# A change to a kernel

A Trainium2 kernel in raw Bass. Each change is traced through the code before it is run; then its result is given, and at the end why.

## The inputs

From the reference program:

~~~python
D_MODEL = 1024
BATCH = 1
SEQ = 256
DEPTH = 2
CTX_LEN = 256
GRID_W = 64
GLA_HEADS = 4
GLA_KEY = D_MODEL // 2
GLA_VAL = D_MODEL
GLA_DK = GLA_KEY // GLA_HEADS
GLA_DV = GLA_VAL // GLA_HEADS
GLA_GATE_RANK = 16
GLA_TAU = 16.0
GLA_CHUNK = 64
MLA_HEADS = D_MODEL // 128
MLA_Q_RANK = 3 * D_MODEL // 8
MLA_KV_RANK = D_MODEL // 4
MLA_NOPE = 128
MLA_ROPE = 64
MLA_V = 128
MLA_SCALE = (MLA_NOPE + MLA_ROPE) ** -0.5
ROPE_F = MLA_ROPE // 4
ROPE_BASE = 10000.0
Q_BLOCK = 128
CONV_CH = D_MODEL
CONV_WIDTH = 31
D_FF = 128 * ((8 * D_MODEL // 3 + 127) // 128)
FFN_CONV_WIDTH = 3
DN_ALPHA = (2.0 * DEPTH) ** 0.25
DN_BETA = (8.0 * DEPTH) ** -0.25
NORM_EPS = 1e-6
IN_SPLITS = (GLA_KEY, GLA_KEY, GLA_VAL, GLA_VAL, GLA_GATE_RANK, GLA_GATE_RANK,
             MLA_Q_RANK, MLA_KV_RANK, MLA_ROPE, 2 * CONV_CH, 3 * D_MODEL)
N_IN = sum(IN_SPLITS)
N_MIXERS = 4
HEAD_DIM = 64
N_HEADS = D_MODEL // HEAD_DIM
ROT_DIM = HEAD_DIM // 4
ROPE_THETA = 500000.0
N_HEADS_DIL = 8
def setup_inputs(seed=0):
    out = dict(first_inputs(seed))
    for name, value in second_inputs(seed + 1).items():
        if name != "x":
            out[name + "_2"] = value
    return out
def setup_inputs(seed=0):
    import zlib
    import numpy as np
    out = dict(_drawn_inputs(seed))
    spreads = {}
    factors = {'ctx': 7.696,
     'c_ctx': 4.781,
     'b_ada': 5.178,
     'b_in': 8.0,
     'gla_wa_f': 8.0,
     'gla_ba_f': 8.0,
     'gla_wa_b': 8.0,
     'gla_ba_b': 8.0,
     'gla_norm_g': 8.0,
     'mla_q_norm': 8.0,
     'mla_kv_norm': 8.0,
     'mla_wuq': 8.0,
     'mla_wukv': 3.214,
     'mla_wo': 2.933,
     'conv_db': 8.0,
     'conv_ln_g': 8.0,
     'conv_ln_b': 8.0,
     'ffn_db': 8.0,
     'g_ple_2': 7.563}
    for name, (base, spread) in spreads.items():
        noise = np.random.default_rng([zlib.crc32(name.encode()), seed]).standard_normal(out[name].shape)
        drawn = base * np.exp(spread * noise) if base else spread * noise
        out[name] = __import__('jax').numpy.asarray(drawn.astype(out[name].dtype))
    for name, factor in factors.items():
        out[name] = (out[name] * factor).astype(out[name].dtype)
    return out
~~~

## The kernel

This version passes the check below. Parts that the changes do not touch are left out, as marked.

~~~python
import math
from contextlib import ExitStack
import numpy as np
import concourse.bass as bass
from concourse import mybir
F32 = mybir.dt.float32
F32R = mybir.dt.float32r
U8 = mybir.dt.uint8
I32 = mybir.dt.int32
ALU = mybir.AluOpType
ACT = mybir.ActivationFunctionType
AX = mybir.AxisListType.X
P = 128
D = 1024
KD = D // P
# ... lines 16 to 18 left out
RING = 3
# ... lines 20 to 38 left out
def shape_constants():
    i = np.arange(P)
    cols, at = ([], []), {}
    def add(name, m, late=0):
        at[name] = (late, sum(c.shape[1] for c in cols[late]), m.shape[1])
# ... lines 44 to 67 left out
    masks = []
    for s in LEVELS:
        same = (i[:, None] // (2 * s)) == (i[None, :] // (2 * s))
        late = (i // s) % 2 == 1
        masks += [same & ~late[:, None] & late[None, :], same & late[:, None] & ~late[None, :]]
# ... lines 73 to 83 left out
    return (np.concatenate(cols[0], 1), np.concatenate(cols[1], 1),
            np.concatenate(masks, 1).astype(np.float32), at)
def vector_rows(a):
# ... lines 87 to 89 left out
    for l in range(2):
# ... lines 91 to 96 left out
        out.append((f"bkr{l}", b[C_KR:C_KR + 64].rearrange("(r p) -> r p", p=64)))
        for name, key in (("ada", "b_ada"), ("baf", "gla_ba_f"), ("bab", "gla_ba_b"), ("gn", "gla_norm_g"),
# ... lines 99 to 107 left out
class Plan:
    def __init__(self):
# ... lines 110 to 112 left out
        self.strand, self.pool, self.turn = "gemm", None, {}
        self.on("gemm", *range(BANKS))
        self.first, self.count, self.chunk0 = {}, {}, {}
        self.units, self.unit_at, self.split_after = [], {}, {}
        self.narrow, self.narrow_done, self.narrow_first, self.narrow_after = [], [], {}, {}
    def on(self, strand, *pool):
        self.strand, self.pool = strand, pool
        self.turn.setdefault(pool, 0)
# ... lines 121 to 124 left out
    def place(self, t):
        self.signals[self.strand] += 1
        b = self.pool[self.turn[self.pool] % len(self.pool)]
        self.turn[self.pool] += 1
        self.used[b] += 1
        self.tile_at[t], self.tile_bank[t], self.tile_use[t] = (self.strand, self.signals[self.strand]), b, self.used[b]
    def tiles(self, name, n):
        self.reserve(name, n)
        for j in range(n):
            self.place(self.first[name] + j)
    def gemm(self, name, chunks, split=lambda i: False, after=lambda j: None, done=0, total=0):
        if not done:
            self.reserve(name, total or sum(ends for _, ends in chunks))
            self.chunk0[name] = len(self.chunk_at)
# ... lines 139 to 157 left out
    def narrow_gemm(self, name, chunks, tiles_of):
        self.narrow_first[name] = len(self.narrow)
        self.reserve(name, sum(sum(ends) for _, ends in chunks))
        self.chunk0[name], t = len(self.chunk_at), self.first[name]
# ... lines 162 to 182 left out
def build(nc, a, consts, late_consts, masks, const_at, out):
# ... lines 184 to 186 left out
    def new(name, shape, at, dt=F32):
        size = (int(np.prod(shape[1:])) * (1 if dt == U8 else 4) + 63) // 64 * 64
        assert at + size <= limit, (name, at + size - limit)
        return nc.alloc_sbuf_tensor_at(name, list(shape), dt, offset=at), at + size
# ... lines 191 to 197 left out
    groups, where, r0 = [], {}, 0
    for name, ap in rows:
        where[name] = r0
        n, did = ap.shape[0], 0
        while did < n:
            k = min(n - did, P - r0 % P)
            groups.append((name, did, k, r0))
            did, r0 = did + k, r0 + k
    NG = (r0 + P - 1) // P
    X, AH, AL, WH, WL, b_at = area(
        base, ("resid", [P, KD, 512]), ("operand_a_hi", [P, KD, 512], F32R), ("operand_a_lo", [P, KD, 512], F32R),
        ("weights_hi", [P, 2, KD, P], F32R), ("weights_lo", [P, 2, KD, P], F32R))
    AF, _ = area(base + KD * 2048, ("operand_a", [P, KD, 512]))
    B, g_at = area(b_at, ("operand_b", [P, KD, 512]))
    G, at = area(g_at, ("merged", [P, KD, 512]))
    RAW, CN, MK, VEC, MOD, CT, SC, RSC, GR, ST, TA, td_at = area(
        at, ("wring", [P, RING, CHUNK]), ("consts", [P, consts.shape[1]]), ("level_masks", [P, masks.shape[1]], U8),
        ("vectors", [P, NG * P]), ("mod", [P, 2, 48, 2]), ("c_cols", [P, 2, KD]), ("silu_c", [P, KD, 2]), ("row_scale", [P, 4]),
        ("gate_rank", [P, 512]), ("stats", [P, 2, 4]), ("tmp_act", [P, 4, 512]))
    TD, t_at = area(td_at, ("tmp_dve", [P, 4, 512]))
    UP, s_at = area(t_at, ("ffn_up", [P, 4, 2, SEQ + 2]))
    WA, BV, _ = area(t_at, ("gate_w", [P, 1024]), ("v_bias", [P, D]))
    SS, _ = area(t_at, ("gla_state", [P, 2, 4, DV]))
    PB, PT, _ = area(t_at, ("probs", [P, 2, 512]), ("probs_t", [P, 2, 512]))
    VS, _ = area(b_at, ("vector_rows", [P, NG, P]))
    AR, _ = area(td_at - 8192 - 64 - 2048, ("mod_rows", [P, 4, P]))
    XT, _ = area(g_at, ("token_rows", [P, 4, D]))
    V, _ = area(g_at, ("gla_v", [P, 4, D]))
    Q, K, CF, CB, AT, E, _ = area(
        s_at, ("gla_q", [P, 4, 512]), ("gla_k", [P, 4, 512]), ("gla_cf", [P, 4, 512]), ("gla_cb", [P, 4, 512]),
        ("gla_att", [P, 2, 4, SEQ]), ("gla_e", [P, 2, 4, SEQ]))
    KT, _ = area(s_at + 4 * 8192, ("gla_kt", [P, 2, 2, 512]))
    CV, SQC, _ = area(base + KD * 4096, ("conv_out", [P, KD, 512]), ("conv_sq", [P, KD, 512]))
    HP, _ = area(base + KD * 6144, ("conv_in", [P, HPS, 2, SEQ + 2 * HALF]))
    QRT, _ = area(base + KD * 6144, ("mla_qr", [P, 4, 512]))
    E2, _ = area(td_at, ("gla_e_more", [P, 2, 4, SEQ]))
    QN, KN, KR, VM, _ = area(s_at, ("mla_qn", [P, MH, 512]), ("mla_kn", [P, MH, 512]), ("mla_kr", [P, 512]),
                             ("mla_v", [P, 4, D]))
    QR = [QRT[:, i, :] for i in range(4)]
    CQ, _ = area(s_at, ("latents", [P, 5, 512]))
    CQS, _ = area(s_at + KD * 2048, ("latent_squares", [P, 5, 512]))
    SQB, _ = area(b_at, ("squares_b", [P, KD, 512]))
    SQG, _ = area(g_at, ("squares_g", [P, KD, 512]))
    H2, _ = area(s_at, ("ffn_h", [P, FT1, 512]))
    H2N, _ = area(s_at, ("ffn_h_split", [P, FT1, 512], F32R))
    QK, V2, C2, PTK, P2, CS, SN, _ = area(
        s_at, ("b2_qk", [P, 24, SEQ]), ("b2_v", [P, 2, 1536]), ("late_consts", [P, late_consts.shape[1]]),
        ("ple_t", [P, 2, SEQ]), ("ple_rows", [P, 2, SEQ]), ("b2_cos", [P, SEQ]), ("b2_sin", [P, SEQ]))
    HN, _ = area(s_at, ("ff_h", [P, 16, 512], F32R))
    Y, SQ2, _ = area(g_at, ("b2_y", [P, KD, SEQ]), ("b2_sq", [P, KD, SEQ]))
    PW, _ = area(b_at + KD * 1024, ("ple_add", [P, KD, SEQ]))
    B2, _ = area(b_at, ("b2_operand", [P, KD, SEQ]))
    ZS, _ = area(td_at - 8192, ("stick_z", [P, 2, 2, 384]))
    LF, _ = area(td_at, ("stick_failures", [P, 2, 2, 384]))
    XS, _ = area(t_at, ("stick_arg", [P, 2, 2, 384]))
    PD, _ = area(t_at, ("dil_probs", [P, 2, 768]))
    PDT, _ = area(g_at, ("dil_probs_t", [P, 2, 768]))
    NH, NL, _ = area(base + KD * 4096, ("narrow_hi", [P, 4, KD, P], F32R), ("narrow_lo", [P, 4, KD, P], F32R))
    AN, _ = area(base + KD * 2048, ("operand_narrow", [P, KD, 512], F32R))
# ... lines 257 to 261 left out
    def low_made(v):
        return (ev("narrow_lo_pool") if low_on_pool(v) else ev("narrow_lo"),
                sum(low_on_pool(i) == low_on_pool(v) for i in range(v + 1)))
# ... lines 265 to 267 left out
    def vec(name, m=0, n=1):
        return VEC[:, where[name] + m:where[name] + m + n]
    pl = Plan()
    def cols_chunk(w, c0, n=256):
        kt = w.shape[0] // P
# ... lines 273 to 280 left out
        pl.gemm(name, [(cols_chunk(w, c0), ends) for c0 in c0s], lambda i: split)
    def deep_phase(name, w, per):
        kt = w.shape[0] // P
# ... lines 284 to 293 left out
                    else lambda j: None)
    def ada_half(l, b, h):
        w = W["w_ada"][l].rearrange("(t p) n -> p t n", p=P)[:, :, b * 512:(b + 1) * 512]
        pl.gemm(f"ada{l}.{b}" if h else f"ada{l}.{b}.0", [([((0, 4, 512), w[:, 4 * h:4 * h + 4, :])], h)])
    ada_late = [(0, b) for b in range(4, 12)] + [(1, b) for b in range(12)]
    ada_planned = [0]
    def ada_due(k, spare):
        return k < 3 * len(ada_late) and (not spare or k % 3 == 2)
    def ada_slot(spare=False):
        k = ada_planned[0]
        if not ada_due(k, spare):
            return
        ada_planned[0] += 1
        pool = pl.pool
        pl.on("gemm", 3)
        if k % 3 < 2:
            ada_half(*ada_late[k // 3], k % 3)
# ... lines 311 to 323 stand in the diff
    for l in range(2):
        win = W["w_in"][l]
        window[l] = [[] for _ in range(16 * len(sets[l]))]
        gap = 2 * len(sets[l])
        for m in range(KD):
            window[l][gap * m + 1 - l].append(("a", m))
            window[l][gap * m + 2 - l].insert(0, ("g", m))
        if l == 0:
            for n in range(3, 32, 6):
                window[0][n] = [("ada",), ("ada",)] + window[0][n]
                window[0][n + 3].append(("ada",))
    mixer_gemm, mixer_side = {0: (0, 1, 2), 1: (0, 1, 2, 3)}, (4, 5, 6, 7)
    def gla_tiles(l):
        pl.on("side", *mixer_side)
        for c0 in sets[l]:
            pl.tiles(f"ga{l}.{c0}.qk", 2)
            for i, (s, d) in enumerate(steps):
# ... lines 341 to 343 left out
    def window_tiles(l):
        win = W["w_in"][l].rearrange("(t p) n -> p t n", p=P)
        for items in window[l]:
            for what, *of in items:
                pl.on("gemm", *mixer_gemm[l])
                if what == "ada":
# ... lines 350 to 494 left out
    pe_done = {"gemm": nc.alloc_semaphore("pe_done"), "side": nc.alloc_semaphore("side_done")}
    bank_free = [nc.alloc_semaphore(f"bank_free{b}") for b in range(BANKS)]
    ring_in = [nc.alloc_semaphore(f"ring_in{s}") for s in range(RING)]
    events = {}
    def ev(name):
        if name not in events:
            events[name] = nc.alloc_semaphore(name)
        return events[name]
    def done(t):
        strand, count = pl.tile_at[t]
        return pe_done[strand], count
    def made(t):
        return pe_done[pl.tile_at[t][0]], 1
    def freed(t):
        return bank_free[pl.tile_bank[t]], pl.tile_use[t]
    def free(t):
        return bank_free[pl.tile_bank[t]], 1
    def bank(t, n0=0, n1=512):
        return PS[:, pl.tile_bank[t], n0:n1]
# ... lines 514 to 516 left out
    def slot(n):
        return RAW[:, n % RING, :]
# ... lines 519 to 522 left out
        if spec[0] == "half":
            return w[:, 0:KD * P].rearrange("p (t n) -> p t n", n=P)[:, :, 64 * spec[1]:64 * spec[1] + 64]
        if spec[0] == "uq":
            return w[:, 0:3 * 384].rearrange("p (t n) -> p t n", n=384)[:, :, P * spec[1]:P * spec[1] + P]
        if spec[0] == "uqr":
            return w[:, 0:3 * 384].rearrange("p (t n) -> p t n", n=384)[:, :, 256 + 64 * spec[1]:320 + 64 * spec[1]]
        if spec[0] == "ukv":
            return w[:, 1024 * spec[1]:1024 * spec[1] + 1024].rearrange("p (h c) -> p h c", c=P)
        _, kt, n = spec
        return w[:, 0:kt * n].rearrange("p (t n) -> p t n", n=n)
    ring_count, per_slot = [], [0] * RING
    for n, loads in enumerate(pl.loads):
        per_slot[n % RING] += 16 * len(loads)
        ring_count.append(per_slot[n % RING])
    def toks(l):
        return 512 if l == 0 else 256
    def segs(l):
# ... lines 540 to 546 stand in the diff
    def value_tile(name, m):
        return F[f"{name}.{m // 2 * 2 + 1}"] + m % 2
    def level_e(n):
        return (E if n % 4 < 2 else E2)[:, n % 2, :, :]
    assert ada_planned[0] == 3 * len(ada_late)
    def mla_fillers(l):
        tiles = [("co", q) for q in range(2, 16)] + [("mo", m) for m in range(KD)]
        n_units = 16 * len(sets[l])
        return [tiles[len(tiles) * u // n_units:len(tiles) * (u + 1) // n_units] for u in range(n_units)]
    def due(l, n):
        def items(step, what):
            return [item for item in window[l][step] if item[0] == what] if 0 <= step < len(window[l]) else []
        return items(n - 2, "ada") + items(n - (2 if l else 3), "g")
    def due_late(l):
        return [item for n in range(3) for item in due(l, len(window[l]) + n)]
    core = ExitStack()
    block = core.enter_context(nc.Block())
    @block.sync
    def _(sp):
# ... lines 566 to 577 stand in the diff
                        sp.wait_ge(*done(pl.last("down0")))
                    sp.wait_ge(ev("zeroed"), l + 1)
                    sp.dma_start(WA[0:16, 0:512], a["gla_wa_f"][l]).then_inc(ev("gate_w_in"), 16)
                    sp.dma_start(WA[16:32, 512:1024], a["gla_wa_b"][l]).then_inc(ev("gate_w_in"), 16)
                    sp.dma_start(BV[:, :], a["b_in"][l, C_V:C_V + D].partition_broadcast(P))\
                        .then_inc(ev("v_bias_in"), 16)
            if n == pl.chunk0["sqk"] + RING:
                sp.wait_ge(*done(pl.last("ln2_1")))
                sp.dma_start(C2[:, :], late_consts).then_inc(ev("late_in"), 16)
                sp.dma_start(CS[:, :].bitcast(I32), a["positions_2"][0].partition_broadcast(P))\
                    .then_inc(ev("late_in"), 16)
            for l in range(2):
                if n == (pl.chunk0["sqk"] + RING if l == 0 else pl.chunk0["ffin1.0"]):
                    if l:
                        sp.wait_ge(*done(F["pt0"]))
                    for t in range(2):
                        sp.dma_start(P2[:, t, :], a["p_2"][l, 0, t * P:(t + 1) * P, :]).then_inc(ev("ple_in"), 16)
        for n, loads in enumerate(pl.loads):
            small_loads(n)
            if n >= RING:
                if n - RING in pl.split_after:
                    sp.wait_ge(ev("w_lo"), pl.split_after[n - RING])
                elif n - RING in pl.narrow_after:
                    for v in range(pl.narrow_after[n - RING] - 2, pl.narrow_after[n - RING]):
                        sp.wait_ge(*low_made(v))
                else:
                    sp.wait_ge(pe_done["gemm"], pl.chunk_at[n - RING])
            for spec, src in loads:
                sp.dma_start(part(n, spec), src).then_inc(ring_in[n % RING], 16)
        for t in range(2):
            for h in range(2):
                sp.wait_ge(*freed(F["xout"] + 2 * t + h))
            sp.dma_start(out[0, t * P:(t + 1) * P, :], XT[:, t, :]).then_inc(ev("stored"), 16)
        sp.wait_ge(ev("stored"), 32)
# ... lines 612 to 615 left out
        if kt == KD:
            return c, w[:, :, j * P:(j + 1) * P], KD
        half = (kt + 1) // 2
        return c, w[:, j * half:min(j * half + half, kt), :], min(half, kt - j * half)
    def narrow_near(v, u):
        return v < len(pl.narrow) and pl.narrow[v][0] < pl.narrow[u][0] + RING
    def unit(u):
        _, c, j = pl.units[u]
        spec = pl.loads[c][0][0]
        if spec[0] == "half":
            return c, slot(c)[:, 0:KD * P].rearrange("p (t n) -> p t n", n=P)
        return c, part(c, spec)[:, :, j * P:(j + 1) * P]
    @block.gpsimd
    def _(pool):
        pool.memset(VS[:, :, :], 0.0).then_inc(ev("rows_zeroed"), 1)
        pool.memset(RSC[:, :], EPS).then_inc(ev("eps_set"), 1)
# ... lines 632 to 638 stand in the diff
                               SRC[name][did:did + k, :]).then_inc(ev("rows_in"), 16)
        for u in range(len(pl.units)):
            c, w = unit(u)
            pool.wait_ge(ev("w_hi"), u + 1)
            pool.tensor_tensor(WL[:, u % 2, :, :], w, WH[:, u % 2, :, :].bitcast(F32),
                               ALU.subtract).then_inc(ev("w_lo"), 1)
        pool.wait_ge(*done(pl.last("down0")))
        pool.memset(WA[0:32, :], 0.0).then_inc(ev("zeroed"), 1)
        for v in range(len(pl.narrow)):
            if low_on_pool(v):
                _, w, kn = narrow_weights(v)
                pool.wait_ge(ev("narrow_hi"), v + 1)
                pool.tensor_tensor(NL[:, v % 4, 0:kn, :], w, NH[:, v % 4, 0:kn, :].bitcast(F32),
                                   ALU.subtract).then_inc(ev("narrow_lo_pool"), 1)
    @block.tensor
    def _(pe):
# ... lines 655 to 657 left out
        def arrived(n):
            pe.wait_ge(ring_in[n % RING], ring_count[n])
# ... lines 660 to 676 left out
        def cols_a(name, n, skip=0):
# ... lines 678 to 680 left out
            for t in range(F[name] + skip, F[name] + N[name]):
                parts(t, n, None)
        def first_tiles(n, ready, *names):
            tiles = []
            for name, count in names:
                c = pl.chunk0[name]
# ... lines 687 to 707 left out
        def cols(name, kt, opnd, n, ready=None, after=lambda i: None, skip=0):
            c, t, seen = pl.chunk0[name] + skip // 2, F[name] + skip, 0
# ... lines 710 to 726 left out
        def rows_of(name, tokens):
            if F[name] in pl.unit_at:
                for t in range(F[name], F[name] + N[name]):
                    parts(t, 0, None, tokens)
                return
            c, t = pl.chunk0[name], F[name]
# ... lines 733 to 762 left out
        def narrow_cols(name, ready=None, add=None):
# ... lines 764 to 775 left out
            for i in range(N[name]):
# ... lines 777 to 794 left out
        def narrow_rows(name):
            for i in range(N[name]):
# ... lines 797 to 824 left out
        def narrow_deep(name, half, ready, add=None):
# ... lines 826 to 841 left out
        def deep(name, kt, per, opnd, n, ready):
            c, t = pl.chunk0[name], F[name]
# ... lines 844 to 857 left out
        def branch(name, opnd, n, ready, halves=range(KD)):
            for half in halves:
                gate = half % 2 == 0
                c, t = pl.chunk0[f"{name}.{half}"], F[f"{name}.{half}"]
# ... lines 862 to 889 left out
        def turn(t, pairs):
            start_tile(t)
            for i, src in enumerate(pairs):
                mm = pe.transpose(bank(t, i * P, i * P + P), src, cn("ident"))
            mm.then_inc(*made(t))
        opnd_a, opnd_b = [0], [0]
        def a_ready():
            n0 = opnd_a[0]
            opnd_a[0] += KD
            return lambda k: pe.wait_ge(ev("operand_a"), n0 + k + 1)
        def b_ready(n=KD):
            n0 = opnd_b[0]
            opnd_b[0] += n
            return lambda k: pe.wait_ge(ev("operand_b"), n0 + k + 1)
        def counter(name, n):
            n0 = counters.get(name, 0)
# ... lines 906 to 912 stand in the diff
                start_tile(t)
            arrived(c)
            w = part(c, (0, 4, 512))
            for k in range(4):
                for j in range(4):
                    mm = pe.matmul(bank(t, 0, P)[32 * j:32 * j + 2, :], SC[:, 4 * h + k, :],
                                   w[:, k, j * P:(j + 1) * P], start=h + k == 0, stop=4 * h + k == KD - 1)
            mm.then_inc(*made(t))
        def ada_turn(l, b):
            t = F[f"adat{l}.{b}"]
            start_tile(t)
            pe.wait_ge(*freed(F[f"ada{l}.{b}"]))
            pe.transpose(bank(t, 0, P), AR[:, b % 4, :], cn("ident")).then_inc(*made(t))
        ada_done = [0]
        def ada_slot(spare=False):
            k = ada_done[0]
            if not ada_due(k, spare):
                return
            ada_done[0] += 1
            if k % 3 < 2:
# ... lines 933 to 950 stand in the diff
                c0, i = sets[l][n_step // 16], n_step % 16
                s, d = STEPS[i]
                if i == 0:
                    t = F[f"ga{l}.{c0}.qk"]
                    for b in range(2):
                        start_tile(t + b)
                        for h in range(4):
                            blk = slice(c0 + b * P, c0 + b * P + P)
                            mm = pe.matmul(bank(t + b, h * P, h * P + P), K[:, h, blk], Q[:, h, blk],
                                           start=True, stop=True)
                        mm.then_inc(*made(t + b))
                e_step[0] += 1
                pe.wait_ge(ev("decayed"), e_step[0])
                e = level_e(n_step)
                t = F[f"ga{l}.{c0}.{i}"]
                for b in range(1 if s == P else 2):
# ... lines 967 to 984 left out
                for i in ["qk", *range(16)]:
                    for t in range(N[f"ga{l}.{c0}.{i}"]):
# ... lines 987 to 1010 left out
        def mla(l):
# ... lines 1012 to 1024 left out
            for u in range(n_units):
# ... lines 1026 to 1028 left out
                turn(F[f"m{l}.t{u}"], [PB[:, u % 2, j * P:(j + 1) * P] for j in range(nk // P)])
# ... lines 1030 to 1039 left out
        for l in range(2):
# ... lines 1041 to 1053 left out
            for d in range(2):
                for tok in range(2):
                    turn(F[f"kt{l}"] + 2 * d + tok, [E[:, d, h, tok * P:(tok + 1) * P] for h in range(4)])
# ... lines 1057 to 1073 left out
            for n_step, _ in enumerate(gla(l)):
                for what, *of in window[l][n_step]:
                    if what == "ada":
                        ada_slot()
                    else:
                        m, half = of[0], what == "g"
                        t = F[f"conv{l}.{m}"] + half
                        arrived(pl.chunk0[f"conv{l}.{m}"])
                        start_tile(t)
                        w = part(pl.chunk0[f"conv{l}.{m}"], ("pair", half))
# ... lines 1084 to 1086 left out
            for j in range(4):
                c, t = pl.chunk0[f"r{l}.{j}"], F[f"r{l}.{j}"]
# ... lines 1089 to 1112 left out
            c, t = pl.chunk0[f"uq{l}"], F[f"uq{l}"]
# ... lines 1114 to 1130 left out
            c, t = pl.chunk0[f"ukv{l}"], F[f"ukv{l}"]
# ... lines 1132 to 1151 left out
            for i in list(range(N[f"uq{l}"])):
# ... lines 1153 to 1178 left out
        for l in range(2):
            if l == 0:
# ... lines 1181 to 1185 left out
                for i in range(N["sv"]):
# ... lines 1187 to 1228 left out
            else:
# ... lines 1230 to 1242 left out
                for i in range(N["dv"]):
# ... lines 1244 to 1269 left out
                for u in range(17):
                    if u < 16:
                        counter("probs", 1)(0)
                        for jt in range(u % 2 + 1):
                            turn(F[f"d.t{u}"] + jt,
# ... lines 1275 to 1289 left out
            turn(F[f"pt{l}"], [P2[:, tok, j * P:(j + 1) * P] for j in range(2) for tok in range(2)])
            c, t = pl.chunk0[f"pw{l}"], F[f"pw{l}"]
# ... lines 1292 to 1302 left out
        for t in range(2):
            for h in range(2):
                turn(F["xout"] + 2 * t + h, [X[:, 4 * h + m, t * P:(t + 1) * P] for m in range(4)])
# ... lines 1306 to 1317 left out
    def _(act):
        def op(dst, src, f, inc, **kw):
            act.activation(dst, src, f, **kw).then_inc(*inc)
        n_own, n_root = [0], [0]
        def own(dst, src, f, **kw):
            n_own[0] += 1
            act.activation(dst, src, f, **kw).then_inc(ev("act_chain"), 1)
            act.wait_ge(ev("act_chain"), n_own[0])
# ... lines 1326 to 1330 left out
        def split(u):
# ... lines 1332 to 1334 left out
            act.wait_ge(ring_in[c % RING], ring_count[c])
            if u >= 2:
                act.wait_ge(*done(pl.units[u - 2][0]))
            op(WH[:, u % 2, :, :], w, ACT.Copy, (ev("w_hi"), 1))
        def product(t):
            if t in pl.unit_at:
# ... lines 1341 to 1343 left out
                if n_split[0] == u + 1 < len(pl.units) and pl.units[u + 1][1] < pl.units[u][1] + RING:
# ... lines 1345 to 1347 left out
        def narrow(u, more=3):
            while n_narrow[0] <= u + more and narrow_near(n_narrow[0], u):
# ... lines 1350 to 1352 left out
                act.wait_ge(ring_in[c % RING], ring_count[c])
                if v >= 4:
                    act.wait_ge(pe_done["gemm"], pl.narrow_done[v - 4])
                op(NH[:, v % 4, 0:kn, :], w, ACT.Copy, (ev("narrow_hi"), 1))
        def square(m):
            op(SQ2[:, m, :], X[:, m, 0:SEQ], ACT.Square, (ev("squares"), 1))
        def high(g, m):
            op(AN[:, m, 0:SEQ], X[:, m, 0:SEQ], ACT.Copy, (ev("n_hi"), 1), scale=vec(g, m))
# ... lines 1361 to 1373 left out
        def ahead(t):
# ... lines 1375 to 1377 left out
            if n_split[0] == u < len(pl.units) and pl.units[u][1] < pl.units[u - 2][1] + RING:
                split(u)
        def modulated(dst, l, what, m, n_segs):
            for s in range(n_segs):
                i = slice(s * SEQ, (s + 1) * SEQ)
                ins = act.activation(dst[:, i], X[:, m, i], ACT.Identity, scale=mod(l, what + 1, m, s),
# ... lines 1384 to 1391 left out
        def operand_split(l):
            hi = AN[:, :, 0:SEQ] if l else AH
            def one(m):
# ... lines 1395 to 1400 left out
                op(hi[:, m, :], TD[:, m % 2, 0:toks(l)], ACT.Copy, (ev("a_hi"), 1))
            return one
        def gates(name, l, off, n, keep=False):
            for m in range(KD):
# ... lines 1405 to 1408 left out
                op(CV[:, m, 0:n] if keep else TA[:, 2 + m % 2, 0:n], bank(t, 0, n), ACT.Sigmoid, free(t), bias=vec(f"bbg{l}", off + m))
                yield
        def residual(name, l, what, n, sq, old, meanwhile={}):
            def square(m):
# ... lines 1413 to 1415 left out
                op(sq[:, m, 0:n], X[:, m, 0:n], ACT.Square, (ev("resid_sq"), 1))
            for m in range(KD):
# ... lines 1418 to 1423 left out
                for s in segs(l):
                    i = slice(s * SEQ, (s + 1) * SEQ)
                    ins = act.activation(TA[:, m % 2, i], bank(t, s * SEQ, (s + 1) * SEQ), ACT.Copy,
                                         scale=mod(l, what, m, s))
                ins.then_inc(*free(t))
                if m:
                    square(m - 1)
            square(KD - 1)
            x_sum[0] += KD
        def scaled(l, g, b, n, then):
            root(TD[:, 3, 0:n])
            for m in range(KD):
                act.wait_ge(ev("normed"), normed[0] + 1)
                op(X[:, m, 0:n], X[:, m, 0:n], ACT.Identity, (ev("x_ready"), 1), scale=vec(f"{g}{l}", m),
                   bias=vec(f"{b}{l}", m))
                normed[0] += 1
                act.wait_ge(ev("x_ready"), normed[0])
                then(m)
        x_sum, normed, probs_u, e_n, st_n = [0], [0], [0], [0], [0]
# ... lines 1443 to 1448 stand in the diff
            if b >= 4:
                act.wait_ge(*done(F[f"adat{l}.{b - 4}"]))
            elif l:
                act.wait_ge(*done(F[f"adat0.{8 + b}"]))
            for j in range(4):
                r = slice(32 * j, 32 * j + 2)
                ins = act.activation(AR[r, b % 4, :], bank(t, 0, P)[r, :], ACT.Copy)
            ins.then_inc(*free(t))
        def run(gen):
            for _ in gen:
                pass
        ada_seen = [0]
        def ada_slot(spare=False):
            k = ada_seen[0]
            if not ada_due(k, spare):
                return
            ada_seen[0] += 1
# ... lines 1466 to 1471 left out
        def gla_item(l, what, of):
            if what == "ada":
                ada_slot()
            elif what == "g":
# ... lines 1476 to 1482 left out
                op(HP[:, m % HPS, 0:n // SEQ, HALF:HALF + SEQ], bank(t, 0, n).rearrange("p (s n) -> p s n", n=SEQ),
                   ACT.Sigmoid, free(t), bias=vec(f"bcg{l}", m))
        def gla(l):
# ... lines 1486 to 1493 left out
            for n_step in range(n_steps):
# ... lines 1495 to 1498 left out
                if i == 0:
                    for b in range(2):
                        act.wait_ge(*done(ga + b))
                        op(AT[:, b, :, b * P:(b + 1) * P], bank(ga + b).rearrange("p (h i) -> p h i", h=4), ACT.Copy,
# ... lines 1503 to 1505 left out
                if 1 <= i <= 2:
                    t = F[f"ga{l}.{c0}.{i - 1}"]
                    act.wait_ge(*done(t))
                    op(AT[:, 0, :, P:2 * P] if i == 1 else AT[:, 1, :, 0:P],
                       bank(t).rearrange("p (h i) -> p h i", h=4), ACT.Copy, free(t))
                if i == 15 and c0 == 0:
                    for d, cum in enumerate((CF, CB)):
                        act.wait_ge(*done(pl.last(f"ga{l}.{c0}.{12 + d}")))
                        op(E[:, d, :, :], cum[:, :, 0:SEQ], ACT.Exp, (ev("end_exp"), 1), scale=1.0 / TAU)
                yield
                if i < 15:
                    continue
                for h in range(4):
                    t = F[f"go{l}.{c0}"] + h
                    act.wait_ge(*done(t))
                    if h == 0:
                        act.wait_ge(*freed(F[f"z{l}"] + 7))
                        if l == 0 and c0 == 0:
                            act.wait_ge(ev("gla_normed"), 2)
                    act.activation(B[:, 2 * h:2 * h + 2, c0:c0 + SEQ], bank(t).rearrange("p (e i) -> p e i", e=2),
                                   ACT.Copy)
                    op(TA[:, h, :], bank(t), ACT.Square, free(t))
# ... lines 1528 to 1537 stand in the diff
                t = F[f"z{l}"] + m
                act.wait_ge(*done(t))
                if m >= 2:
                    act.wait_ge(*freed(t - 2))
                ta = TA[:, m % 2, :]
                own(ta, bank(t), ACT.Abs, bias=vec(f"baf{l}" if m < 4 else f"bab{l}", m % 4))
                own(ta, ta, ACT.Exp, scale=-1.0)
                op(ta, ta, ACT.Ln, (ev("softplus"), 1), bias=1.0)
            for d in range(2):
                act.wait_ge(ev("state_diff"), st_n[0] + 1)
                st_n[0] += 1
                op(E[:, d, :, :], E[:, d, :, :], ACT.Exp, (ev("state_exp"), 1), scale=1.0 / TAU)
            for i in range(4):
                t = F[f"kt{l}"] + i
                act.wait_ge(*done(t))
                op(KT[:, i // 2, i % 2, :], bank(t), ACT.Copy, free(t))
            act.wait_ge(*freed(pl.last(f"v{l}")))
            for i in range(4):
                t = F[f"st{l}"] + i
                act.wait_ge(*done(t))
                op(SS[:, i // 2, 2 * (i % 2):2 * (i % 2) + 2, :], bank(t).rearrange("p (h e) -> p h e", h=2),
                   ACT.Copy, free(t))
# ... lines 1560 to 1565 left out
            for m in range(KD):
# ... lines 1567 to 1572 left out
                act.activation(TA[:, m % 2, 0:n], bank(t, 0, n), ACT.Sigmoid,
                               bias=vec(f"br{l}", m)).then_inc(ev("r_sig"), 1)
# ... lines 1575 to 1582 left out
            def latent(m):
                t = F[f"cq{l}"] + m if m < 3 else F[f"ckv{l}"] + m - 3
                nn = n if m < 3 else 512
                b = vec(f"bcq{l}", m) if m < 3 else vec(f"bckv{l}", m - 3)
# ... lines 1587 to 1603 left out
            def conv_sigmoid(m):
# ... lines 1605 to 1607 left out
                op(TA[:, m % 2, 0:n], CV[:, m, 0:n], ACT.Sigmoid, (ev("conv_sig"), 1), scale=vec(f"clg{l}", m),
                   bias=vec(f"clb{l}", m))
            for i in range(12):
# ... lines 1611 to 1614 left out
                op(dst, bank(t, 0, n), ACT.Copy, free(t))
# ... lines 1616 to 1619 left out
            for i in range(16):
# ... lines 1621 to 1623 left out
                op(dst, bank(t), ACT.Copy, free(t))
# ... lines 1625 to 1644 left out
            for u in range(n_units):
# ... lines 1646 to 1650 left out
                op(PT[:, u % 2, 0:nk], bank(t, 0, nk), ACT.Copy, free(t))
# ... lines 1652 to 1673 left out
            def first_tap(m, half):
                if m >= 2:
                    act.wait_ge(ev("ffn_h") if half else ev("ffn_gated"), FT1 + m - 1 if half else m - 1)
                op(TD[:, 2 * (m % 2) + half, 0:SEQ], UP[:, 2 * half + m % 2, 0, 0:SEQ], ACT.Identity,
                   (ev("first_tap"), 1), scale=vec("fdw1", half * FT1 + m), bias=vec("fdb1", half * FT1 + m))
            def hidden_high(m):
                act.wait_ge(ev("ffn_full"), m + 1)
                op(H2N[:, m, 0:SEQ], TD[:, 2 * (m % 2) + 1, 0:SEQ], ACT.Copy, (ev("ffn_hi"), 1))
            for i in range(2 * FT1):
# ... lines 1683 to 1690 left out
                op(UP[:, 2 * half + m % 2, 0:len(segs(l)), 1:1 + SEQ],
                   bank(t, 0, n).rearrange("p (s n) -> p s n", n=SEQ), ACT.Copy, free(t))
# ... lines 1693 to 1712 left out
        def rows_scaled(name):
            for i in range(N[name]):
# ... lines 1715 to 1717 left out
                for k in range(2):
                    ins = act.activation(V2[:, k, i * 256:(i + 1) * 256], bank(t, k * 256, k * 256 + 256), ACT.Copy,
                                         scale=RSC[:, k:k + 1])
                ins.then_inc(*free(t))
        for l in range(2):
            def updated(m):
                act.wait_ge(ev("resid2"), resid2[0] + m + 1)
            if l == 0:
# ... lines 1726 to 1747 left out
                op(RSC[:, 0:2], bank(t, 0, 2), ACT.Copy, free(t))
# ... lines 1749 to 1765 left out
            else:
                deviation2(RS, F["mpre1"])
                for i in range(24):
# ... lines 1769 to 1771 left out
                    op(QK[:, i, :], bank(t, 0, SEQ), ACT.Copy, free(t))
                t = F["rc1"]
                act.wait_ge(*done(t))
                op(RSC[:, 0:2], bank(t, 0, 2), ACT.Copy, free(t))
# ... lines 1776 to 1785 left out
                for u in range(16):
                    if u < 15:
                        dexp(u + 1)
                    for jt in range(u % 2 + 1):
# ... lines 1790 to 1793 left out
                        op(PDT[:, u % 2, jt * 384:(jt + 1) * 384], bank(t, 0, 384), ACT.Copy, free(t))
            ahead2 = {5: 0, 6: 1, 7: 3}
            for m in range(KD):
# ... lines 1797 to 1806 left out
                op(Y[:, m, :], bank(t, 0, SEQ), ACT.Copy, free(t))
# ... lines 1808 to 1810 left out
            for h in range(2):
                for m in range(16):
# ... lines 1813 to 1816 left out
                    op(HN[:, m, 0:SEQ], TD[:, 2 + m % 2, 0:SEQ], ACT.Copy, (ev("ff_hi"), 1))
                def both(m):
# ... lines 1819 to 1822 left out
                    else:
# ... lines 1824 to 1827 left out
                        op(Y[:, m, :], bank(t, 0, SEQ), ACT.Copy, free(t))
# ... lines 1829 to 1837 left out
            op(PTK[:, :, :], bank(t).rearrange("p (k n) -> p k n", k=2), ACT.Copy, free(t))
            for m in range(KD):
                t = F[f"pw{l}"] + m
                act.wait_ge(*done(t))
                op(PW[:, m, :], bank(t, 0, SEQ), ACT.Copy, free(t))
# ... lines 1843 to 1865 left out
        for i in range(4):
            t = F["xout"] + i
            act.wait_ge(*done(t))
            op(XT[:, i // 2, i % 2 * 512:i % 2 * 512 + 512], bank(t), ACT.Copy, free(t))
    @block.vector
    def _(dve):
        n_own = [0]
        def own(ins):
            n_own[0] += 1
            ins.then_inc(ev("dve_chain"), 1)
            dve.wait_ge(ev("dve_chain"), n_own[0])
        tt, stt, ts = dve.tensor_tensor, dve.scalar_tensor_tensor, dve.tensor_scalar
        def operand_a():
            for m in range(KD):
                dve.wait_ge(*freed(F["xin"] + m))
                for s in range(2):
                    i = slice(s * SEQ, (s + 1) * SEQ)
                    ins = ts(AF[:, m, i], X[:, m, i], mod(0, 1, m, s), mod(0, 0, m, s), ALU.mult, ALU.add)
# ... lines 1884 to 1944 left out
        def residual(name, n, sq, meanwhile=lambda m: None):
# ... lines 1946 to 1954 left out
            for m in range(KD):
# ... lines 1956 to 1959 left out
                stt(X[:, m, 0:n], X[:, m, 0:n], ALPHA, TA[:, m % 2, 0:n], ALU.mult, ALU.add)\
                    .then_inc(ev("resid_sum"), 1)
                dve.wait_ge(ev("resid_sum"), r_sum[0])
                if m:
                    ins = tt(TD[:, 0, 0:n], X[:, 0, 0:n] if m == 1 else TD[:, 0, 0:n], X[:, m, 0:n], ALU.add)
# ... lines 1965 to 1971 left out
        def layer_norm(t, n, then=lambda m: None):
            def centred(m):
                own(tt(X[:, m, 0:n], X[:, m, 0:n], TD[:, 2, 0:n], ALU.subtract))
# ... lines 1975 to 1978 left out
            for m in range(KD):
                if m >= 2:
                    centred(m)
                tt(X[:, m, 0:n], X[:, m, 0:n], TD[:, 3, 0:n], ALU.mult).then_inc(ev("normed"), 1)
                if m >= 2:
                    then(m - 2)
            then(KD - 2)
            then(KD - 1)
        def rotate(t, x, cos, sin, event, k):
            dve.wait_ge(*done(t))
            tt(TD[:, k, 0:SEQ], bank(t, 0, SEQ), sin, ALU.mult).then_inc(*free(t))
            own(tt(x, x, cos, ALU.mult))
            dve.wait_ge(*freed(t))
            tt(x, x, TD[:, k, 0:SEQ], ALU.add).then_inc(ev(event), 1)
        def run(gen):
            for _ in gen:
                pass
        merged, n_root, n_dev = [0], [0], [0]
# ... lines 1997 to 2004 stand in the diff
            dve.wait_ge(*done(t))
            dve.tensor_copy(VEC[:, i * 512:i * 512 + w], bank(t, 0, w)).then_inc(*free(t))
        def ada_mod(l, b):
            t = F[f"adat{l}.{b}"]
            dst = MOD[:, l, 4 * b:4 * b + 4, :]
            dve.wait_ge(*done(t))
            tt(dst, bank(t, 0, P).rearrange("p (m s) -> p m s", s=32)[:, :, 0:2],
               vec(f"ada{l}", 4 * b, 4).unsqueeze(2).broadcast_to([P, 4, 2]), ALU.add).then_inc(*free(t))
            dve.wait_ge(*freed(t))
            if b in (2, 3, 8, 9):
                own(ts(dst, dst, 1.0, None, ALU.add))
        ada_seen = [0]
        def ada_slot(spare=False):
            k = ada_seen[0]
            if not ada_due(k, spare):
                return
            ada_seen[0] += 1
            if k % 3 == 2:
                ada_mod(*ada_late[k // 3])
        for b in range(4):
            ada_mod(0, b)
        e_n, st_n, p_n = [0], [0], [0]
        for l in range(2):
            n = toks(l)
# ... lines 2029 to 2034 stand in the diff
               ALU.add).then_inc(*free(t))
            def keys(m0, m1):
                for m in range(m0, m1):
                    t = F[f"k{l}"] + m
                    dve.wait_ge(*done(t))
                    ts(K[:, m, :], bank(t), vec(f"bk{l}", m), None, ALU.add).then_inc(*free(t))
            keys(0, 2 * l)
            for m in range(8):
                t = F[f"z{l}"] + m
                b = vec(f"baf{l}" if m < 4 else f"bab{l}", m % 4)
                dve.wait_ge(*done(t))
                dve.wait_ge(ev("softplus"), 8 * l + m + 1)
                own(ts(TD[:, 0, :], bank(t), b, 0.0, ALU.add, ALU.min))
                cum = (CF if m < 4 else CB)[:, m % 4, :]
                for s in range(2):
                    i = slice(s * SEQ, (s + 1) * SEQ)
# ... lines 2051 to 2066 left out
            for m in range(4):
                t = F[f"q{l}"] + m
                dve.wait_ge(*done(t))
                ts(Q[:, m, 0:n], bank(t, 0, n), vec(f"bq{l}", m), DK ** -0.5, ALU.add, ALU.mult).then_inc(*free(t))
# ... lines 2071 to 2089 left out
            def taps():
                for m in range(KD):
                    dst = CV[:, m, 0:n].rearrange("p (s n) -> p s n", n=SEQ)
                    for k in range(TAPS):
                        src = HP[:, m % HPS, 0:ns, k:k + SEQ]
                        w = vec(f"cdw{l}", k * KD + m)
                        if k == 0:
                            dve.wait_ge(*freed(F[f"conv{l}.{m}"]))
                            own(ts(dst, src, w, vec(f"cdb{l}", m), ALU.mult, ALU.add))
# ... lines 2099 to 2109 left out
            def conv_in(m):
# ... lines 2111 to 2113 left out
                stt(x, bank(t, 0, n).rearrange("p (s n) -> p s n", n=SEQ), vec(f"bca{l}", m), x, ALU.add,
# ... lines 2115 to 2137 left out
            def pick(c0, i):
# ... lines 2139 to 2141 left out
                for b in range(2):
# ... lines 2143 to 2149 left out
                    mask = MK[:, mi * P:(mi + 1) * P]
# ... lines 2151 to 2171 left out
            for n_step in range(n_steps):
# ... lines 2173 to 2183 left out
                for what, *of in due(l, n_step):
                    if what == "g":
                        conv_in(*of)
                    elif what == "ada":
# ... lines 2188 to 2204 left out
            for m in range(KD):
# ... lines 2206 to 2208 left out
                stt(TD[:, 0, 0:n], bank(t, 0, n), vec(f"br{l}", m), TA[:, m % 2, 0:n], ALU.add,
# ... lines 2210 to 2213 left out
                stt(B[:, m, 0:n], TD[:, 0, 0:n], vec(f"gn{l}", m), B[:, m, 0:n], ALU.mult,
# ... lines 2215 to 2231 left out
            ts(KR[:, :], bank(t), vec(f"bkr{l}"), None, ALU.add).then_inc(*free(t))
            for i, (m0, m1, nn, name) in enumerate(((0, 3, n, "qn"), (3, 5, 512, "kvn"))):
                rms(F[f"cs{l}"] + i, nn, P * (m1 - m0), TD[:, 0, 0:nn])
                for m in range(m0, m1):
                    stt(B[:, m, 0:nn], CQ[:, m, 0:nn], vec(f"{name}{l}", m - m0), TD[:, 0, 0:nn], ALU.mult,
# ... lines 2237 to 2242 left out
            for m in range(KD):
                dve.wait_ge(ev("conv_norm"), KD * l + m + 1)
                dve.wait_ge(ev("conv_sig"), KD * l + m + 1)
                own(ts(CV[:, m, 0:n], CV[:, m, 0:n], vec(f"clg{l}", m), vec(f"clb{l}", m), ALU.mult, ALU.add))
# ... lines 2247 to 2303 left out
            for m in range(FT1):
# ... lines 2305 to 2308 left out
                for half in range(2):
# ... lines 2310 to 2316 left out
                    else:
                        dve.wait_ge(*freed(t))
                        own(ts(dst, u[:, :, 0:SEQ], vec(f"fdw{l}", i), vec(f"fdb{l}", i), ALU.mult, ALU.add))
                    own(stt(dst, u[:, :, 1:1 + SEQ], vec(f"fdw{l}", 2 * FT1 + i), dst, ALU.mult, ALU.add))
                    stt(dst, u[:, :, 2:2 + SEQ], vec(f"fdw{l}", 4 * FT1 + i), dst, ALU.mult,
# ... lines 2322 to 2349 left out
        def operand2(g, m):
            n_low[0] += 1
            dve.wait_ge(ev("n_hi"), n_low[0])
            stt(AN[:, m, SEQ:512], X[:, m, 0:SEQ], vec(g, m), AN[:, m, 0:SEQ].bitcast(F32), ALU.mult,
# ... lines 2354 to 2359 left out
        def post(t, name, g, g2):
            dve.wait_ge(*freed(t))
            own(dve.reciprocal(RSP, RSP))
            for m in range(KD + 1):
                if m < KD:
                    dve.wait_ge(*freed(F[name] + m))
                    own(stt(TD[:, m % 2, 0:SEQ], Y[:, m, :], vec(g, m), RSP, ALU.mult, ALU.mult))
                    resid2[0] += 1
                    tt(X[:, m, 0:SEQ], X[:, m, 0:SEQ], TD[:, m % 2, 0:SEQ], ALU.add).then_inc(ev("resid2"), 1)
# ... lines 2369 to 2371 left out
        for l in range(2):
# ... lines 2373 to 2381 left out
            if l == 0:
# ... lines 2383 to 2412 left out
                for i in range(N["sv"]):
# ... lines 2414 to 2442 left out
            else:
# ... lines 2444 to 2456 left out
                for i in range(N["dv"]):
# ... lines 2458 to 2528 left out
            def add_row(m):
# ... lines 2530 to 2533 left out
                tt(X[:, m, 0:SEQ], X[:, m, 0:SEQ], TD[:, m % 2, 0:SEQ], ALU.add).then_inc(ev("resid2"), 1)
# ... lines 2535 to 2552 left out
def kernel(**inputs):
# ... lines 2554 to 2558 left out
    early, late, masks, const_at = shape_constants()
    arrays, aps = {}, {}
    for name in [*_INS, "early_consts", "late_consts", "level_masks"]:
        v = {"early_consts": early, "late_consts": late, "level_masks": masks}.get(name)
        v = _np.ascontiguousarray(inputs[name] if v is None else v)
        arrays[f"in_{name}_dram"] = v
        aps[name] = nc.dram_tensor(f"in_{name}_dram", v.shape, _mybir.dt.from_np(v.dtype), kind="ExternalInput").ap()
# ... lines 2566 to 2569 left out
~~~

## The check

Each version is built for the chip and then run in the instruction-level simulator with its race detector on. The run must end, and the outputs must be finite and agree with the reference within bounds. A version can fail by a data race, a semaphore race, a deadlock, NaN or inf, wrong values, a read of memory that it has not written, or a refusal by the build. The simulator fills memory that was never written with NaN and refuses most reads of bytes that still belong to an earlier tile.

## Change 1, to the kernel above

~~~diff
--- before.py
+++ after.py
@@ -311,13 +311,15 @@
         else:
             pl.tiles("adat{}.{}".format(*ada_late[k // 3]), 1)
         pl.on("gemm", *pool)
+    pl.tiles("xin", KD)
     for b in range(4):
+        if b == 3:
+            pl.tiles("vec", (NG + 3) // 4)
+            for e in range(3):
+                pl.tiles(f"adat0.{e}", 1)
         for h in range(2):
             ada_half(0, b, h)
-    pl.tiles("vec", (NG + 3) // 4)
-    pl.tiles("xin", KD)
-    for b in range(4):
-        pl.tiles(f"adat0.{b}", 1)
+    pl.tiles("adat0.3", 1)
     sets = {0: [256, 0], 1: [0]}
     steps = [(s, d) for s in [P] + LEVELS for d in range(2)]
     window = {}
@@ -540,7 +542,7 @@
         return range(2 if l == 0 else 1)
     F, N = pl.first, pl.count
     SRC = dict(rows)
-    n_rows = sum(2 if g[0][:3] == "bkr" else 1 for g in groups)
+    n_rows = [sum(2 if g[0][:3] == "bkr" else 1 for g in groups[i::2]) for i in range(2)]
     STEPS = steps
     def gate_tile(name, m):
         return F[f"{name}.{m // 2 * 2}"] + m % 2
@@ -566,12 +568,13 @@
         for i, c in enumerate((a["c"][0], a["c_ctx"])):
             sp.dma_start(CT[:, i, :], c.rearrange("(t p) -> p t", p=P), allow_slow_non_contiguous=True).then_inc(ev("c_in"), 16)
         def small_loads(n):
-            if n == RING:
+            if n == 0:
                 sp.dma_start(CN[:, :], consts).then_inc(ev("consts_in"), 16)
-                sp.dma_start(TD.rearrange("p a n -> p (a n)")[:, 0:masks.shape[1]], masks).then_inc(ev("masks_in"), 16)
                 for t in range(2):
                     sp.dma_start(XT[:, t, :], a["x"][0, t * P:(t + 1) * P, :]).then_inc(ev("tokens_in"), 16)
                     sp.dma_start(XT[:, 2 + t, :], a["ctx"][0, t * P:(t + 1) * P, :]).then_inc(ev("tokens_in"), 16)
+            if n == pl.chunk0["gr0"] + 1:
+                sp.dma_start(TD.rearrange("p a n -> p (a n)")[:, 0:masks.shape[1]], masks).then_inc(ev("masks_in"), 16)
             for l in range(2):
                 if n == pl.chunk0[f"gr{l}"]:
                     if l:
@@ -632,7 +635,7 @@
         pool.memset(WA[0:32, :], 0.0).then_inc(ev("zeroed"), 1)
         pool.memset(AR[:, :, :], 0.0).then_inc(ev("mod_zeroed"), 1)
         pool.wait_ge(ev("rows_zeroed"), 1)
-        for name, did, k, r in groups:
+        for name, did, k, r in groups[0::2]:
             w = SRC[name].shape[1]
             for rep in range(2 if name[:3] == "bkr" else 1):
                 pool.dma_start(VS[r % P:r % P + k, r // P, rep * w:rep * w + w],
@@ -906,7 +909,6 @@
             counters[name] = n0 + n
             return lambda k: pe.wait_ge(ev(name), n0 + k + 1)
         counters = {}
-        pe.wait_ge(ev("silu_c"), 2)
         def ada(l, b, h):
             c, t = pl.chunk0[f"ada{l}.{b}" if h else f"ada{l}.{b}.0"], F[f"ada{l}.{b}"]
             if h == 0:
@@ -933,18 +935,22 @@
                 ada(*ada_late[k // 3], k % 3)
             else:
                 ada_turn(*ada_late[k // 3])
-        for b in range(4):
-            for h in range(2):
-                ada(0, b, h)
         pe.wait_ge(ev("consts_in"), 16)
-        pe.wait_ge(ev("rows_in"), 16 * n_rows)
-        for i in range(N["vec"]):
-            turn(F["vec"] + i, [VS[:, g, :] for g in range(4 * i, min(4 * i + 4, NG))])
         pe.wait_ge(ev("tokens_in"), 64)
         for m in range(KD):
             turn(F["xin"] + m, [XT[:, t, m * P:(m + 1) * P] for t in range(4)])
+        pe.wait_ge(ev("silu_c"), 2)
         for b in range(4):
-            ada_turn(0, b)
+            if b == 3:
+                pe.wait_ge(ev("rows_in"), 16 * n_rows[0])
+                pe.wait_ge(ev("rows_in_act"), 16 * n_rows[1])
+                for i in range(N["vec"]):
+                    turn(F["vec"] + i, [VS[:, g, :] for g in range(4 * i, min(4 * i + 4, NG))])
+                for e in range(3):
+                    ada_turn(0, e)
+            for h in range(2):
+                ada(0, b, h)
+        ada_turn(0, 3)
         e_step = [0]
         def gla(l):
             for n_step in range(16 * len(sets[l])):
@@ -1443,6 +1449,12 @@
         for i in range(2):
             act.wait_ge(ev("c_in"), 32)
             op(TA[:, i, 0:KD], CT[:, i, :], ACT.Sigmoid, (ev("sigmoid_c"), 1))
+        act.wait_ge(ev("rows_zeroed"), 1)
+        for name, did, k, r in groups[1::2]:
+            w = SRC[name].shape[1]
+            for again in range(2 if name[:3] == "bkr" else 1):
+                act.dma_start(VS[r % P:r % P + k, r // P, again * w:again * w + w],
+                              SRC[name][did:did + k, :]).then_inc(ev("rows_in_act"), 16)
         def ada_rows(l, b):
             t = F[f"ada{l}.{b}"]
             act.wait_ge(*done(t))
@@ -1528,10 +1540,6 @@
         act.wait_ge(ev("mod_zeroed"), 1)
         for b in range(4):
             ada_rows(0, b)
-        for i in range(KD):
-            t = F["xin"] + i
-            act.wait_ge(*done(t))
-            op(X[:, i, :], bank(t), ACT.Copy, free(t))
         for l in range(2):
             n = toks(l)
             for m in range(8):
@@ -1997,8 +2005,10 @@
         for i in range(2):
             dve.wait_ge(ev("sigmoid_c"), i + 1)
             tt(SC[:, :, i], CT[:, i, :], TA[:, i, 0:KD], ALU.mult).then_inc(ev("silu_c"), 1)
-        dve.wait_ge(ev("masks_in"), 16)
-        own(dve.tensor_copy(MK[:, :], TD.rearrange("p a n -> p (a n)")[:, 0:masks.shape[1]]))
+        for i in range(KD):
+            t = F["xin"] + i
+            dve.wait_ge(*done(t))
+            dve.tensor_copy(X[:, i, :], bank(t)).then_inc(*free(t))
         for i in range(N["vec"]):
             t = F["vec"] + i
             w = min(4, NG - 4 * i) * P
@@ -2029,6 +2039,8 @@
             assert l == 0 or ada_seen[0] == 3 * len(ada_late)
             if l == 0:
                 operand_a()
+                dve.wait_ge(ev("masks_in"), 16)
+                own(dve.tensor_copy(MK[:, :], TD.rearrange("p a n -> p (a n)")[:, 0:masks.shape[1]]))
             t = F[f"gr{l}"]
             dve.wait_ge(*done(t))
             ts(GR[0:32, :], bank(t)[0:32, :], VEC[0:32, where[f"bgr{l}"]:where[f"bgr{l}"] + 1], None,
~~~

### Trace

1. Hunks in diff order.
- Plan: `xin` (8 tiles) placed first; `vec` and `adat0.0..2` placed before `ada0.3`; `adat0.3` last.
- `n_rows` becomes two counts, over `groups[0::2]` and `groups[1::2]`.
- sync: consts and tokens load at n == 0; masks load into TD at chunk `gr0`+1.
- gpsimd: loads even groups into VS, `rows_in`.
- tensor: the `silu_c` wait moves after the xin turns; ada, vec and adat turns are reordered.
- scalar: odd groups loaded into VS, `rows_in_act`; the X copies are removed.
- vector: X copies from the xin banks are added; the MK copy moves behind `operand_a()`.

2. Does the PE order match the plan, since `pe_done` is counted? Plan: xin signals 1-8, ada0.0, ada0.1, ada0.2 at 9-11, vec, adat0.0-2, ada0.3, adat0.3. PE: xin turns, `ada(0,b,h)` for b = 0, 1, 2, then at b == 3 the vec turns, three `ada_turn`, `ada(0,3,0)`, `ada(0,3,1)`, `ada_turn(0, 3)`. The sequences are identical.

3. Row loads. Group 0 goes to gpsimd, group 1 to ACT, and so on; each group owns rows r..r+k. A `bkr` group issues two DMAs and adds 2 to its own list's count, so the PE waits 16·n_rows[0] and 16·n_rows[1] are full totals. ACT waits `rows_zeroed` before its writes. ACT-issued plain fp32 DMA is legal. Each semaphore is waited on only at its full total, which is what the Trainium skill on DMA asks for.

4. Do XT or CN loaded at n == 0 land on live bytes? XT sits at `g_at`, 16 KiB above VS at `b_at`. The old load also had no wait against the VS memset, and the distance is unchanged. The first reader is a PE turn behind `consts_in` 16 and `tokens_in` 64. Ordered.

5. Masks. SP reaches n = chunk0["gr0"]+1 after issuing gr0. With ada chunks 0 to 7 and gr0 at 8, issuing chunk 8 needs chunk 5 consumed, which is ada0.2's second half. That needs no masks, so no cycle forms. The DVE copies TD to MK through `own` before `own(ts(TD[:, 0, :]...` in the z loop. Printed `operand_a` writes AF, not TD. No TD conflict in the printed lines.

6. X. The DVE copies `X[:, i, :]` and frees the bank. `operand_a` has `dve.wait_ge(*freed(F["xin"] + m))` before reading X, so that same-engine read is guarded. fp32 PSUM to SBUF on VectorE is legal. Printed ACT reads of X come after DVE events such as the residual sum.

7. Deadlock over banks. With the eight-bank pool, xin takes 0-7 and ada0.0-2 take 0, 1, 2. Row counts printed in part (96 for b_ada, 496 for conv taps, 264 for FFN taps, others) suggest NG near 8 to 12, so vec takes two or three tiles; with three: 3, 4, 5. adat0.0, .1, .2 take 6, 7, 0; ada0.3 takes 1; adat0.3 takes 2. xin is freed by the DVE straight after silu, ada by ACT's `ada_rows`, vec and adat by the DVE in PE order. ACT `ada_rows(0,3)` follows `ada_rows(0,2)`. Nothing waits in a circle.

8. VEC is written by the DVE: `dve.tensor_copy(VEC[:, i * 512:i * 512 + w], bank(t, 0, w)).then_inc(*freed…)`, printed as `free(t)`. Next on the same engine, `ada_mod(0, 0)` waits `done(F["adat0.0"])` and then reads `vec("ada0", 0, 4)` in `tt`. Does any wait imply that the copy has completed? There is no `own` and no `wait_ge(*freed(vec))` between them.

9. Old order for comparison: ada0.0-3 in banks 0-3, vec in 4, 5, 6, then xin in 7, 0, 1, ..., 6, then adat. Starting the xin tiles in banks 4, 5, 6 needed the vec tiles' frees, and adat came later on the PE. So the DVE's wait on `done(adat0.0)` carried the VEC copies' completion back. Eight xin tiles over eight banks give this cover for any small vec count.

10. New order: the adat0.0 tile in bank 6 needs only xin+6's free, an increment issued before the vec copies. `ada_turn` further waits `freed(ada0.0)`, an ACT increment that depends on ada matmuls and `mod_zeroed`. The vec turns themselves use banks 3-5, last freed by xin copies. adat0.1 needs xin+7, adat0.2 needs ada0.0. None of these carries a vec free. With two vec tiles adat0.0 falls on bank 5, whose previous user is again xin. The path that ordered VEC is gone.

11. Is program order on the DVE enough? The Trainium skill on VectorE says the DRAIN does not make a same-engine read-after-write safe without a semaphore, though one intervening DVE op removed the stale read in its measurement. The `ada0` rows come early in `rows`, so vec tiles 1 and 2 may intervene on the chip; that does not supply a semaphore edge for a race detector. The kernel's own practice, `own(...)` and `wait_ge(*freed(t))` before printed same-engine rereads, including inside `ada_mod`, fits a checker that wants that edge. The suspicion stands.

12. The row-load split, masks move and X move close. What remains is the VEC write followed by `ada_mod(0, 0)` on the vector engine with no completion edge, present on every schedule because bank assignment is static. Values would probably be right, so the forecast is the race detector reporting VEC first. The uncertainty is how strictly it treats same-engine accesses and the omitted body of `start_tile`.

Verdict before the run: it fails with a data race (chance of passing: 24 in 100).

### Result

The version failed with a data race.

~~~text
RaceCondition: Single-core race (core 0)
READ(vectors_60) without proper synchronization with prior op WRITE(vectors_60) which is DVE instruction #11, but this READ is only synchronized with DVE instructions through #9.
Prior Instruction I-19797 : DVE TensorCopy wait:S[pe_done]>=15 out=[dt.float32@vectors_60_set:[[1408, 128], [1, 512]]] in=[dt.float32@banks_set+1536:[[4096, 128], [1, 512]]]  update:S[bank_free3]++1
Current Instruction I-19803 : DVE TensorTensor wait:S[pe_done]>=18 out=[dt.float32@mod_61_set:[[192, 128], [1, 8]]] in=[dt.float32@banks_set+3072:[[4096, 128], [32, 4], [1, 2]], dt.float32@vectors_60_set+63:[[1408, 128], [1, 4], [0, 2]]] op=AluOpType.add  update:S[bank_free6]++1
~~~

## Trying a fix

Steps 8 to 10 found this fault. DVE instruction #11 is the first vec copy, from bank 3. The read at `vectors_60_set+63` is the `tt` of `ada_mod(0, 0)`, whose bank 6 was last freed by #9, the `xin` copy of index 6. A completion wait on each vec copy is owed.

~~~diff
--- before.py
+++ after.py
@@ -2015,4 +2015,5 @@
             dve.wait_ge(*done(t))
             dve.tensor_copy(VEC[:, i * 512:i * 512 + w], bank(t, 0, w)).then_inc(*free(t))
+            dve.wait_ge(*freed(t))
         def ada_mod(l, b):
             t = F[f"adat{l}.{b}"]
~~~

Each wait asks for the increment that its own copy posts, so every VEC column is complete before `ada_mod(0, 0)`, and later DVE signals carry that completion to ACT. No count, bank or space changes. The copy needs nothing issued after it, so no cycle forms. The remaining risk is a second race hidden by this one, in the moved masks load or among left-out lines; it appears small. Chance of passing: 84 in 100.

The patched version passed the check.

The run confirms that the wait after each vec copy closes the race and that the moved masks load and the new plan order hid no second fault in the simulator; the patched version was not run on a chip. The patch cures the fault. It gives up only the overlap of a vec copy with the start of the next DVE instruction. The reorder stays whole, and no other place needs mending in the printed lines.

## Why change 1 failed

The deciding rule comes from the message: a same-engine read needs a synchronised write. In the kernel before the change, `xin` tiles in the vec banks needed the vec frees, so the later adat signal carried the copies' completion. The Trainium skill on VectorE agrees that the DRAIN gives no such safety, but it measured that one intervening DVE op removed the stale read. Two copies intervene here, so harm on a chip is unclear.

The trace in hindsight. The forecast before the run was right. Steps 8 to 10 decided it and hold.

Step 2 is false in "ada0.0, ada0.1, ada0.2 at 9-11": each `ada` call ends in `mm.then_inc(*made(t))`, once per half, so they take 9 to 14. Vec then takes 15 to 17 and adat0.0 takes 18, as the message prints.

Step 7's NG "near 8 to 12" was a guess; the row pitch of 1408 in the message makes it 11, hence three vec tiles. Step 5's gr0 at chunk 8 rested on left-out lines. The result settles step 12's doubts about same-engine strictness and about `start_tile` carrying a vec free. The patched version passed with the row-load split, the masks move and the X move in place, which agrees with step 12 on those.

To carry over. When tiles are reordered over rotating PSUM banks, check for each same-engine write and reread whether the old order's bank-free waits carried the completion, and whether the new order still does.
